# Down projection: own weight sums moved to dedicated buffers, fetched and added ahead of their steps, with new step plans

A Trainium2 kernel in Tile, reviewed for correctness before it was run.

## The reference

~~~python
import jax, jax.numpy as jnp
from jax import lax
import numpy as np
D_MODEL = 2048
BATCH = 1
SEQ = 256
DEPTH = 1
HEAD_DIM = 128
N_FOX = 6
N_SB = 6
N_MEM = 4
N_MEM_TOK = 256
D_FF = 5632
CONV_W = 3
BLOCK_Q = 128
N_BRANCH = 3
EPS = 1e-6
FOX_W = N_FOX * HEAD_DIM
SB_W = N_SB * HEAD_DIM
MEM_W = N_MEM * HEAD_DIM
IN_COLS = 3 * FOX_W + N_FOX + 3 * SB_W + MEM_W + N_BRANCH * D_MODEL
kernel_name = 'fox_stickbreak_memory_gated_hybrid'
def rms_norm(t, g):
    tf = t.astype(jnp.float32)
    y = tf * lax.rsqrt(jnp.mean(tf * tf, axis=-1, keepdims=True) + EPS)
    return (y * g.astype(jnp.float32)).astype(t.dtype)
def split_heads(t, n):
    b, s, _ = t.shape
    return t.reshape(b, s, n, HEAD_DIM).transpose(0, 2, 1, 3)
def merge_heads(t):
    b, h, s, d = t.shape
    return t.transpose(0, 2, 1, 3).reshape(b, s, h * d)
def to_blocks(t):
    b, h, s = t.shape[:3]
    nb = s // BLOCK_Q
    t = t.reshape((b, h, nb, BLOCK_Q) + t.shape[3:])
    return jnp.moveaxis(t, 2, 0)
def from_blocks(t):
    nb, b, h, q, d = t.shape
    return jnp.moveaxis(t, 0, 2).reshape(b, h, nb * q, d)
def forgetting_attention(q, k, v, log_f):
    s_len = q.shape[2]
    scale = HEAD_DIM ** -0.5
    c = jnp.cumsum(log_f, axis=-1)
    key_pos = jnp.arange(s_len)
    def block(args):
        q_blk, c_blk, i = args
        q_pos = i * BLOCK_Q + jnp.arange(BLOCK_Q)
        s = jnp.einsum('bhqd,bhkd->bhqk', q_blk, k).astype(jnp.float32) * scale
        s = s + c_blk[..., :, None] - c[..., None, :]
        s = jnp.where(key_pos[None, :] <= q_pos[:, None], s, -jnp.inf)
        p = jax.nn.softmax(s, axis=-1)
        return jnp.einsum('bhqk,bhkd->bhqd', p.astype(v.dtype), v)
    nb = s_len // BLOCK_Q
    out = lax.map(block, (to_blocks(q), to_blocks(c), jnp.arange(nb)))
    return from_blocks(out)
def stick_breaking_attention(q, k, v):
    s_len = q.shape[2]
    scale = HEAD_DIM ** -0.5
    key_pos = jnp.arange(s_len)
    def block(args):
        q_blk, i = args
        q_pos = i * BLOCK_Q + jnp.arange(BLOCK_Q)
        z = jnp.einsum('bhqd,bhkd->bhqk', q_blk, k).astype(jnp.float32) * scale
        before = key_pos[None, :] < q_pos[:, None]
        log_beta = jax.nn.log_sigmoid(z)
        log_1m = jnp.where(before, log_beta - z, 0.0)
        log_remain = lax.cumsum(log_1m, axis=log_1m.ndim - 1, reverse=True) - log_1m
        a = jnp.where(before, jnp.exp(log_beta + log_remain), 0.0)
        return jnp.einsum('bhqk,bhkd->bhqd', a.astype(v.dtype), v)
    nb = s_len // BLOCK_Q
    out = lax.map(block, (to_blocks(q), jnp.arange(nb)))
    return from_blocks(out)
def memory_attention(q, k, v):
    s = jnp.einsum('bhqd,bhmd->bhqm', q, k).astype(jnp.float32) * (HEAD_DIM ** -0.5)
    p = jax.nn.softmax(s, axis=-1)
    return jnp.einsum('bhqm,bhmd->bhqd', p.astype(v.dtype), v)
def causal_depthwise_conv(u, w, b):
    c = u.shape[-1]
    y = lax.conv_general_dilated(u, w[:, None, :], window_strides=(1,),
                                 padding=[(CONV_W - 1, 0)],
                                 dimension_numbers=('NWC', 'WIO', 'NWC'),
                                 feature_group_count=c)
    return y + b
def setup_inputs(seed: int = 0) -> dict:
    key = jax.random.key(seed)
    ks = jax.random.split(key, 24)
    f32 = jnp.float32
    nrm = lambda k, shape, fan_in: jax.random.normal(k, shape, f32) * (fan_in ** -0.5)
    gain = lambda k, shape: 1.0 + 0.05 * jax.random.normal(k, shape, f32)
    x = jax.random.normal(ks[0], (BATCH, SEQ, D_MODEL), f32)
    mem = jax.random.normal(ks[1], (BATCH, N_MEM_TOK, D_MODEL), f32)
    b_forget = (jnp.linspace(1.0, 6.0, N_FOX, dtype=f32)[None, :]
                + 0.1 * jax.random.normal(ks[4], (DEPTH, N_FOX), f32))
    return {
        'x': x,
        'mem': mem,
        'g_mix': gain(ks[2], (DEPTH, D_MODEL)),
        'w_in': nrm(ks[3], (DEPTH, D_MODEL, IN_COLS), D_MODEL),
        'b_forget': b_forget,
        'g_q_fox': gain(ks[5], (DEPTH, HEAD_DIM)),
        'g_k_fox': gain(ks[6], (DEPTH, HEAD_DIM)),
        'g_mem': gain(ks[7], (DEPTH, D_MODEL)),
        'w_mem_kv': nrm(ks[8], (DEPTH, D_MODEL, 2 * MEM_W), D_MODEL),
        'g_q_mem': gain(ks[9], (DEPTH, HEAD_DIM)),
        'g_k_mem': gain(ks[10], (DEPTH, HEAD_DIM)),
        'w_br_fox': nrm(ks[11], (DEPTH, FOX_W, D_MODEL), FOX_W),
        'w_br_sb': nrm(ks[12], (DEPTH, SB_W, D_MODEL), SB_W),
        'w_br_mem': nrm(ks[13], (DEPTH, MEM_W, D_MODEL), MEM_W),
        'b_gate': 0.01 * jax.random.normal(ks[14], (DEPTH, N_BRANCH, D_MODEL), f32),
        'w_out': nrm(ks[15], (DEPTH, D_MODEL, D_MODEL), D_MODEL),
        'g_ffn': gain(ks[16], (DEPTH, D_MODEL)),
        'w_up': nrm(ks[17], (DEPTH, D_MODEL, 2 * D_FF), D_MODEL),
        'conv_w': nrm(ks[18], (DEPTH, CONV_W, 2 * D_FF), CONV_W),
        'conv_b': 0.01 * jax.random.normal(ks[19], (DEPTH, 2 * D_FF), f32),
        'w_down': nrm(ks[20], (DEPTH, D_FF, D_MODEL), D_FF),
    }
def reference(x, mem, g_mix, w_in, b_forget, g_q_fox, g_k_fox, g_mem, w_mem_kv,
              g_q_mem, g_k_mem, w_br_fox, w_br_sb, w_br_mem, b_gate, w_out,
              g_ffn, w_up, conv_w, conv_b, w_down):
    b, s, _ = x.shape
    cuts = np.cumsum([FOX_W, FOX_W, FOX_W, N_FOX, SB_W, SB_W, SB_W, MEM_W]).tolist()
    for l in range(DEPTH):
        h = rms_norm(x, g_mix[l])
        proj = h @ w_in[l]
        fq, fk, fv, f_logit, sq, sk, sv, mq, gates = jnp.split(proj, cuts, axis=-1)
        qa = rms_norm(split_heads(fq, N_FOX), g_q_fox[l])
        ka = rms_norm(split_heads(fk, N_FOX), g_k_fox[l])
        va = split_heads(fv, N_FOX)
        log_f = jax.nn.log_sigmoid(f_logit.astype(jnp.float32) + b_forget[l].astype(jnp.float32))
        o_fox = merge_heads(forgetting_attention(qa, ka, va, log_f.transpose(0, 2, 1)))
        o_sb = merge_heads(stick_breaking_attention(split_heads(sq, N_SB), split_heads(sk, N_SB),
                                                    split_heads(sv, N_SB)))
        mkv = rms_norm(mem, g_mem[l]) @ w_mem_kv[l]
        mk, mv = jnp.split(mkv, 2, axis=-1)
        qm = rms_norm(split_heads(mq, N_MEM), g_q_mem[l])
        km = rms_norm(split_heads(mk, N_MEM), g_k_mem[l])
        o_mem = merge_heads(memory_attention(qm, km, split_heads(mv, N_MEM)))
        g = jax.nn.sigmoid(gates.reshape(b, s, N_BRANCH, D_MODEL) + b_gate[l])
        merged = (g[:, :, 0] * (o_fox @ w_br_fox[l])
                  + g[:, :, 1] * (o_sb @ w_br_sb[l])
                  + g[:, :, 2] * (o_mem @ w_br_mem[l]))
        x = x + merged @ w_out[l]
        h2 = rms_norm(x, g_ffn[l])
        u = causal_depthwise_conv(h2 @ w_up[l], conv_w[l], conv_b[l])
        u_gate, u_val = jnp.split(u, 2, axis=-1)
        x = x + (jax.nn.silu(u_gate) * u_val) @ w_down[l]
    return x
_drawn_inputs = setup_inputs
def setup_inputs(seed=0):
    import zlib
    import numpy as np
    out = dict(_drawn_inputs(seed))
    spreads = {}
    factors = {'g_q_fox': 6.513,
     'g_k_fox': 7.273,
     'g_mem': 8.0,
     'g_q_mem': 8.0,
     'g_k_mem': 8.0,
     'b_gate': 8.0,
     'conv_b': 29.339,
     'g_ffn': 5.923}
    for name, (base, spread) in spreads.items():
        noise = np.random.default_rng([zlib.crc32(name.encode()), seed]).standard_normal(out[name].shape)
        drawn = base * np.exp(spread * noise) if base else spread * noise
        out[name] = __import__('jax').numpy.asarray(drawn.astype(out[name].dtype))
    for name, factor in factors.items():
        out[name] = (out[name] * factor).astype(out[name].dtype)
    return out
~~~

## The kernel before

This version passed the check below.

Parts that the change does not touch are left out, as marked.

~~~python
from collections import deque
from contextlib import ExitStack
import concourse.bass as bass
import concourse.tile as tile
from concourse import mybir
from concourse.masks import make_identity
from concourse._compat import with_exitstack
F32 = mybir.dt.float32
F32R = mybir.dt.float32r
AF = mybir.ActivationFunctionType
ALU = mybir.AluOpType
AX = mybir.AxisListType
P = 128
S = 256
NT = S // P
D = 2048
KT = D // P
HD = 128
N_FOX, N_SB, N_MEM = 6, 6, 4
FOX_W, SB_W, MEM_W = N_FOX * HD, N_SB * HD, N_MEM * HD
D_FF = 5632
FT = D_FF // P
EPS = 1e-6
SCALE = HD ** -0.5
NEG = -3.0e38
C_LOGIT = 3 * FOX_W
C_SB = C_LOGIT + N_FOX
C_MQ = C_SB + 3 * SB_W
C_GATE = C_MQ + MEM_W
PIECE = 1024
WBUFS = 4
SBUFS = 4
BLOCKS = 14
WINDOW = 2
PLANS = ("eeee" + "sse" * 5 + "eee", "e" + "ssse" * 4 + "sss" + "ee")
OWN = {(0, 1), (0, 3), (0, 5), (0, 7), (0, 9), (1, 3), (1, 7), (1, 11)}
AHEAD = 2
GATE_PLANS = (("e" * 8, "essessee", "essessee"), ("eeesssee", "essessee", "essessee"))
GATE_SEVENS = 4
EARLY = (
    (0, 1, 1), (0, 1, 3), (0, 2, 1), (0, 2, 3), (1, 0, 1), (1, 0, 2), (1, 1, 1), (1, 1, 3), (1, 2, 1), (1, 2, 3),
    (0, 3, 1), (0, 3, 2), (1, 3, 0), (1, 3, 1), (1, 3, 2),
)
EARLY_AT = (4, 9, 14, 20, 26, 32, 38, 50, 56, 62, 68, 74, 80, 92, 94)
OUT_PLANS = ("eeesssee", "eessseee")
OUT_SEVENS = 3
NSEVEN = tuple(plan.count("s") for plan in PLANS)
NFORM = max(NSEVEN)
@with_exitstack
def hybrid_block(
    ctx: ExitStack,
    tc: tile.TileContext,
    x: bass.AP,
    mem: bass.AP,
    g_mix: bass.AP,
    w_in: bass.AP,
# ... lines 57 to 74 left out
):
    nc = tc.nc
    nc.scalar.preload_act_table_set("natural_log_exp_and_others")
    cst = ctx.enter_context(tc.tile_pool(name="cst", bufs=1))
    wp = ctx.enter_context(tc.tile_pool(name="wp", bufs=WBUFS))
    xt_pool = ctx.enter_context(tc.tile_pool(name="xt_pool", bufs=1))
    sm = ctx.enter_context(tc.tile_pool(name="sm", bufs=4))
    idle = cst.tile([P, 384], mybir.dt.bfloat16, name="idle")
    nc.vector.memset(idle, 0.0)
    sm_pad = sm.tile([P, 160], F32, tag="pad", bufs=1, name="sm_pad")
    nc.gpsimd.memset(sm_pad, 0.0)
    ppx = ctx.enter_context(ExitStack())
    pp = ppx.enter_context(tc.tile_pool(name="pp", bufs=8, space=bass.MemoryType.PSUM))
    xrs = ctx.enter_context(ExitStack())
    xrp = xrs.enter_context(tc.tile_pool(name="xrp", bufs=1, side="right", reuse_waits="tile"))
    dram = ctx.enter_context(tc.tile_pool(name="dram", bufs=1, space=bass.MemoryType.DRAM))
    pp2 = []
    def bank(name):
        if pp2:
            return two_banks(name)[:, 0]
        return pp.tile([P, 512], F32, tag="bank", name=name)
# ... lines 96 to 102 left out
    def later(gen):
        waiting.append(gen)
    def tick():
        if not pinned[0]:
            more_sums()
        while waiting and len(active) < window[0]:
            active.append([waiting.popleft(), 0])
        for a in list(active):
            if a[1] > 0:
# ... lines 112 to 119 left out
    def more_sums():
        since[0] += 1
        if since[0] in EARLY_AT:
            extras.append([early_sum(*early.pop(0)), 0])
        for a in list(extras):
            if a[1] > 0:
# ... lines 126 to 131 left out
    def until(*names):
        while not issued.issuperset(names):
            yield
    def finish():
# ... lines 136 to 141 left out
    def piece(src, a, n, name):
        raw = wp.tile([P, PIECE], F32, tag="raw", name=f"raw_{name}")
        hi = wp.tile([P, PIECE], F32R, tag="hi", bufs=SBUFS, name=f"hi_{name}")
        lo = wp.tile([P, PIECE], F32R, tag="lo", bufs=SBUFS, name=f"lo_{name}")
        m = a * n
        load = nc.sync.dma_start(raw[:, :m].rearrange("p (a n) -> p a n", a=a), src)
        if pinned[0] or in_order[0]:
            tc.keep_in_program_order(load)
        pin(nc.scalar.copy(hi[:, :m], raw[:, :m]))
        pin(nc.vector.tensor_tensor(lo[:, :m], raw[:, :m], hi[:, :m].bitcast(F32), ALU.subtract))
# ... lines 152 to 155 left out
    def passes(o, xk, t, wh, wl, first, last):
# ... lines 157 to 160 left out
        nc.tensor.matmul(o, lhsT=xh, rhs=wl, start=False, stop=last)
    def product(x_of, w, nk, n0, n, name):
        ps = [bank(f"{name}_{t}") for t in range(NT)]
        wv = w.rearrange("(k p) n -> p k n", p=P)
        for k in range(0, nk, 2):
            a = min(2, nk - k)
            wh, wl = piece(wv[:, k : k + a, n0 : n0 + n], a, n, f"{name}_{k}")
            order = [(j, t) for j in range(a) for t in range(NT)]
            if k + a == nk:
# ... lines 170 to 177 left out
    def transposed(dst, src, g, k, name, between=None):
# ... lines 179 to 194 left out
        if between:
            low(0)
            between()
            high(1)
        else:
            high(1)
            low(0)
        low(1)
    ident = cst.tile([P, P], F32, name="ident")
    make_identity(nc, ident)
    xres = xrp.tile([P, NT, D], F32, name="xres")
    xv = x[0].rearrange("(t p) d -> p t d", p=P)
    mv = mem[0].rearrange("(t p) d -> p t d", p=P)
    memres = xt_pool.tile([P, NT, D], F32, tag="xt", name="memres")
    def load_rows(q, srcs, name):
        n = sum(r for _, r in srcs)
        rows = cst.tile([n, P], F32, name=f"rows_{name}")
# ... lines 212 to 226 left out
    bfor = cst.tile([P, N_FOX], F32, name="bfor")
    ones = cst.tile([P, P], F32, name="ones")
    nc.gpsimd.memset(ones, 1.0)
    upto = cst.tile([P, P], F32, name="upto")
# ... lines 231 to 233 left out
    after = cst.tile([P, P], F32, name="after")
# ... lines 235 to 237 left out
    qscale = cst.tile([P, 1], F32, name="qscale")
    nc.vector.memset(qscale, SCALE)
    keep_busy(7)
    gmem_c = cst.tile([P, KT], F32, name="gmem_c")
    to_columns(rows_mem, gmem_c, "mem")
    gmix_c = cst.tile([P, 2 * KT + 4], F32, name="gmix_c")
# ... lines 244 to 246 left out
    gh = cst.tile([P, 4], F32, name="gh")
    taps = cst.tile([P, 4, 2 * FT], F32, name="taps")
    def constants():
# ... lines 250 to 260 left out
        to_columns(rows_mix, gmix_c, "mix")
        for c, s in enumerate((SCALE, 1.0, SCALE, 1.0)):
            nc.vector.tensor_scalar_mul(gh[:, c : c + 1], gmix_c[:, 2 * KT + c : 2 * KT + c + 1], s)
        yield
# ... lines 265 to 267 left out
    def rsqrt_mean(dst, ss, n, count, name):
        a = sm.tile([P, 16], F32, tag="nwa", name=f"nwa_{name}")
        t = sm.tile([P, 16], F32, tag="nwt", name=f"nwt_{name}")
        y = sm.tile([P, 16], F32, tag="nwy", name=f"nwy_{name}")
        a, t, y = a[:, :n], t[:, :n], y[:, :n]
        nc.vector.tensor_scalar(a, ss, 1.0 / count, EPS, ALU.mult, ALU.add)
        nc.scalar.activation(t, a, AF.Ln)
        nc.scalar.activation(y, t, AF.Exp, scale=-0.5)
# ... lines 276 to 278 left out
    def square_part(ss, src, n, name):
        for t in range(NT):
            junk = sm.tile([P, 512], F32, tag="junk", bufs=2, name=f"junk_{name}_{t}_{n}")
# ... lines 282 to 286 left out
    def row_rstd(dst, ss, name):
        tot = sm.tile([P, NT], F32, tag="tot", name=f"tot_{name}")
        nc.vector.tensor_reduce(tot, ss, AX.X, ALU.add)
        rsqrt_mean(dst, tot, NT, D, name)
    rstd = cst.tile([P, NT], F32, name="rstd")
    rstd_m = cst.tile([P, NT], F32, name="rstd_m")
    rstd_f = cst.tile([P, NT], F32, name="rstd_f")
    ssm = cst.tile([P, NT, 4], F32, name="ssm")
    ssx = cst.tile([P, NT, 4], F32, name="ssx")
    ssf = cst.tile([P, NT, 4], F32, name="ssf")
    mix = ctx.enter_context(ExitStack())
    op = mix.enter_context(tc.tile_pool(name="op", bufs=1))
    bp = mix.enter_context(tc.tile_pool(name="bp", bufs=BLOCKS))
    gp = mix.enter_context(tc.tile_pool(name="gp", bufs=4))
    def block(name, dt=F32):
        return bp.tile([P, 1024], dt, tag="blk", name=name)
# ... lines 303 to 305 left out
    def early_sum(nn, b, p):
        name = f"{nn}_{b}_{p}"
        w, c0 = (wv_in, C_GATE + b * D + nn * PIECE) if b < 3 else (wv_out, nn * PIECE)
        r = [block(f"r{j}_{name}") for j in range(2)]
        for j in range(2):
# ... lines 311 to 321 left out
        sums_of[nn, b, p] = [dram.tile([P, PIECE], F32, name=f"T{j}_{name}") for j in range(2)]
# ... lines 323 to 336 left out
    def norm_heads(ps, rs, name):
        y = plain_heads(ps, rs, name)
        ss = sm.tile([P, NT * 4], F32, tag="hss", name=f"hss_{name}")
        for t in range(NT):
            sq = sm.tile([P, 512], F32, tag="junk", bufs=2, name=f"sq_{name}_{t}")
# ... lines 342 to 345 left out
        r = sm.tile([P, NT * 4], F32, tag="hr", name=f"hr_{name}")
# ... lines 347 to 371 left out
    memT = op.tile([P, KT, 2 * S], F32R, tag="ot", name="memT")
# ... lines 373 to 398 left out
    for k in range(KT):
# ... lines 400 to 419 left out
        if k == 9:
            row_rstd(rstd_m, ssm, "m")
            xT = xt_pool.tile([P, KT, 2 * S], F32R, tag="xt", name="xT")
# ... lines 423 to 437 left out
    oT = op.tile([P, N_FOX + N_SB + N_MEM, 2 * S], F32R, tag="ot", name="oT")
    def softmax_rows(dst, src, name):
        nm = sm.tile([P, 1], F32, tag="nm", name=f"nm_{name}")
        nc.vector.tensor_reduce(nm, src, AX.X, ALU.max, negate=True)
        rs = sm.tile([P, 1], F32, tag="rs", name=f"rs_{name}")
# ... lines 443 to 456 left out
    gxp = gx.enter_context(tc.tile_pool(name="gx", bufs=1, side="right", reuse_waits="tile"))
    rbc = cst.tile([P, S], F32, name="rbc")
    nrstd = cst.tile([P, NT], F32, name="nrstd")
    FS3, FS1, FS2, FS4 = range(4)
    xf = [gxp.tile([P, 4, 2, P], F32R, name=f"xf{p}") for p in range(GATE_SEVENS)]
    def x_forms(p):
        flat = xT[:, 2 * p : 2 * p + 3].rearrange("p k s -> p (k s)").bitcast(F32)
        v = flat[:, :1024].rearrange("p (k l t q) -> p k l t q", k=2, l=2, t=NT)
        d = sm.tile([P, 512], F32, tag="junk", bufs=2, name=f"xd_{p}").rearrange("p (f l q) -> p f l q", f=2, l=2)
# ... lines 466 to 524 left out
    fl = cst.tile([P, NT, N_FOX], F32, name="fl")
# ... lines 526 to 530 left out
    lf = cst.tile([P, NT, N_FOX], F32, name="lf")
    ab = cst.tile([P, NT, N_FOX], F32, name="ab")
    cq = cst.tile([P, NT, N_FOX], F32, name="cq")
# ... lines 534 to 546 left out
    def fox_head(h):
# ... lines 548 to 556 left out
        A = bank(f"fa_{h}")
        B = bank(f"fb_{h}")
# ... lines 559 to 597 left out
    def sb_head(h):
# ... lines 599 to 602 left out
        Z = bank(f"z_{h}")
# ... lines 604 to 651 left out
    def load_1k(src, name):
        at = ring[0][turns[0] % len(ring[0])]
        turns[0] += 1
        if at == "w":
            raw = wp.tile([P, PIECE], F32, tag="raw", name=name)
# ... lines 657 to 660 left out
    def halves(src, name):
        n = src.shape[1]
        hi = wp.tile([P, PIECE], F32R, tag="hi", bufs=SBUFS, name=f"hi_{name}")
        lo = wp.tile([P, PIECE], F32R, tag="lo", bufs=SBUFS, name=f"lo_{name}")
# ... lines 665 to 675 left out
    def by_eight(p, src, X, name, first, last, A):
        w = {}
        def make(k):
            def prep():
                w[k] = halves(load_1k(src(k), f"raw_{name}_{k}"), f"{name}_{k}")
            return prep
# ... lines 682 to 695 left out
        return [(make(k0), (lambda: None) if last else use(k0)), (make(k1), close if last else use(k1))]
    def by_seven(p, src, X, Y, name, first, last, A, F, sums=None):
        k0, k1 = 2 * p, 2 * p + 1
        w, raw = {}, {}
# ... lines 700 to 722 left out
        def u1():
            triple(X[0], A(k1, 0), w["10"])
            triple(X[1], F(p, FS4), w["11"])
        def u2():
            triple(Y[2], F(p, FS1), w["T1"], first, last)
            triple(Y[3], F(p, FS3), w["T3"], first, last)
        def u3():
            triple(Y[1], F(p, FS2), w["T2"], first, last)
            triple(X[2], A(k1, 1), w["T4"])
        return [(p0, u0), (p1, u1), (p2, u2), (p3, u3)]
    gates = {}
    todo_at, g_steps = {}, []
    def behind(n, do):
        todo_at.setdefault(n, []).append(do)
    def gate_block(nn, b, plan, alone):
        name = f"g{nn}_{b}"
        src = lambda k: wv_in[:, k, C_GATE + b * D + nn * PIECE : C_GATE + b * D + (nn + 1) * PIECE]
        X, Y, bgs, gs = [], [], [], []
        s, ns = 0, plan.count("s")
        straight = list(range(KT // 2 - 1, ns - 1, -1))
        rs = lambda t: rstd[:, t : t + 1]
        nr = lambda t: nrstd[:, t : t + 1]
        stt = lambda o, i, r, c, op: pin(nc.vector.scalar_tensor_tensor(o, i, r, c, ALU.mult, op))
        tt = lambda o, i, c: pin(nc.vector.tensor_tensor(o, i, c, ALU.add))
        def bias():
            for n in range(2):
                n0 = nn * PIECE + n * 512
                bg = gp.tile([P, 512], F32, tag="bg", name=f"bg_{name}_{n}")
                keep(nc.sync.dma_start(bg, b_gate[0, b, n0 : n0 + 512].partition_broadcast(P)))
                bgs.append(bg)
        def gather():
            gs.extend(rows_of(block(f"{name}_{n}")) for n in range(2))
            e, f = (sm.tile([P, 512], F32, tag="junk", bufs=2, name=f"{c}_{name}") for c in "ef")
# ... lines 756 to 766 left out
        def evict():
            if not ns:
                gs.extend(rows_of(block(f"{name}_{n}")) for n in range(2))
            for t in range(NT):
                for n in range(2):
                    stt(gs[n][:, t], X[2 * t + n], rs(t), gs[n][:, t] if ns else bgs[n], ALU.add)
            gates[nn, b] = gs
        def curve(n):
            g = gates[nn, b][n]
            pin(nc.scalar.activation(g, g, AF.Sigmoid))
        for i, c in enumerate(plan):
            if c == "s":
                g_steps.extend(by_seven(s, src, X, Y, name, s == 0, s == ns - 1, x_of, xf_of, sums_of.get((nn, b, s))))
                s += 1
                if s == ns:
                    behind(len(g_steps) - 1, lambda: later(gather()))
            else:
                g_steps.extend(by_eight(straight.pop(0), src, X, name, i == 0, i == len(plan) - 1, x_of))
            if i == 0:
                behind(len(g_steps) - 1, bias)
        assert not straight
        end = len(g_steps) - 1
        behind(end, finish)
        behind(end if alone else end + 1, evict)
        for n in range(2):
            behind(end if alone else end + (5 if ns else 13) + n, lambda n=n: curve(n))
    def run_gates():
        for prep, _ in g_steps[:AHEAD]:
            prep()
        for i, (_, use) in enumerate(g_steps):
            if i + AHEAD < len(g_steps):
                g_steps[i + AHEAD][0]()
            use()
            for f in todo_at.pop(i, []):
                f()
            tick()
        assert not todo_at
        g_steps.clear()
    def first_pin():
# ... lines 806 to 808 left out
    def merged_fixed(acc, n):
        yield 2
        tps = []
        for pr in range(2):
            mT[2 * n + pr] = block(f"mT_{n}_{pr}", F32R).rearrange("p (j s) -> p j s", j=2)
            tps.append(bank(f"mt_{n}_{pr}"))
            for j in range(2):
                for t in range(NT):
# ... lines 817 to 819 left out
        for pr in range(2):
            tp = tps[pr].rearrange("p (j s) -> p j s", j=2)
            keep(nc.scalar.copy(mT[2 * n + pr][:, :, :S], tp))
            yield
            keep(
                nc.vector.tensor_tensor(
                    mT[2 * n + pr][:, :, S:], tp, mT[2 * n + pr][:, :, :S].bitcast(F32), ALU.subtract
# ... lines 827 to 846 left out
    for nn in range(2):
        for b in range(3):
            gate_block(nn, b, GATE_PLANS[nn][b], b == 2)
            if nn == 0 and b == 0:
                behind(len(g_steps) - 1, first_pin)
                behind(len(g_steps) - 1, more_raws)
        run_gates()
        pinned[0] = False
        if nn == 1:
            gx.close()
            xrs2 = ctx.enter_context(ExitStack())
            xrp2 = xrs2.enter_context(tc.tile_pool(name="xrp2", bufs=1, side="right", reuse_waits="tile"))
            xres = xrp2.tile([P, NT, D], F32, name="xagain")
            again = [slice(n * 512, (n + 1) * 512) for n in range(4)]
        for n in range(2 * nn, 2 * nn + 2):
            n0 = n * 512
            gate = [gates[nn, b][n % 2] for b in range(3)]
            acc = rows_of(block(f"acc_{n}"))
            for i, (w, k0, nk, b) in enumerate(branches):
                if nn == 1 and again:
                    c = again.pop(0)
                    nc.gpsimd.dma_start(xres[:, :, c], xv[:, :, c])
                for p in {(2, 1): (0,), (2, 2): (1,), (3, 0): (2,)}.get((n, i), ()):
                    m_forms(p)
                ps = product(lambda k: oT[:, k0 + k], w[0], nk, n0, 512, f"b{n}_{b}")
                for t in range(NT):
                    g = gate[b]
                    if i == 0:
                        nc.vector.tensor_tensor(acc[:, t], g[:, t], ps[t], ALU.mult)
                    else:
                        nc.vector.tensor_tensor(g[:, t], g[:, t], ps[t], ALU.mult)
                        nc.vector.tensor_tensor(acc[:, t], acc[:, t], g[:, t], ALU.add)
            later(merged_T(acc, n) if n % 2 == 0 else merged_fixed(acc, n))
    hT = xt_pool.tile([P, KT, 2 * S], F32R, tag="xt", name="hT")
    rb = sm.tile([P, 512], F32, tag="junk", bufs=2, name="rb")[:, :S].rearrange("p (t s) -> p t s", t=NT)
# ... lines 882 to 897 left out
    xkeep = [dram.tile([P, NT, 512], F32, name=f"xkeep{n}") for n in range(4)]
# ... lines 899 to 903 left out
    def out_block(nn, plan):
        name = f"o{nn}"
        src = lambda k: wv_out[:, k, nn * PIECE : (nn + 1) * PIECE]
        X, Y = [], []
        s, ns = 0, plan.count("s")
        straight = list(range(ns, KT // 2))
        xr = lambda t, n: xres[:, t, nn * PIECE + n * 512 : nn * PIECE + (n + 1) * 512]
        tt = lambda o, a, b, op=ALU.add: keep(nc.vector.tensor_tensor(o, a, b, op))
        e, f = [], []
        def part(j):
            if j == 0:
                e.append(sm.tile([P, 512], F32, tag="junk", bufs=2, name=f"e_{name}"))
                f.append(sm.tile([P, 512], F32, tag="junk", bufs=2, name=f"f_{name}"))
                keep(nc.scalar.copy(e[0], Y[0]))
                tt(xr(0, 0), xr(0, 0), Y[0])
                tt(e[0], e[0], Y[1])
            elif j == 1:
                tt(f[0], e[0], Y[2])
                tt(e[0], e[0], Y[3])
                tt(xr(0, 1), xr(0, 1), f[0], ALU.subtract)
            else:
                tt(xr(1, 0), xr(1, 0), e[0])
                tt(e[0], e[0], Y[2])
                tt(xr(1, 1), xr(1, 1), e[0], ALU.subtract)
        def results():
# ... lines 929 to 931 left out
            for n in range(2 * nn, 2 * nn + 2):
                nc.gpsimd.dma_start(xkeep[n], xres[:, :, n * 512 : (n + 1) * 512])
                later(hidden_T(n))
        for i, c in enumerate(plan):
            if c == "s":
                g_steps.extend(by_seven(s, src, X, Y, name, s == 0, s == ns - 1, m_of, mf_of, sums_of.get((nn, 3, s))))
                s += 1
                if s == ns:
                    for j in range(3):
                        behind(len(g_steps) - 1 + j, lambda j=j: part(j))
            else:
                g_steps.extend(by_eight(straight.pop(0), src, X, name, i == 0, i == len(plan) - 1, m_of))
        assert not straight
        behind(len(g_steps) - 1 if nn else len(g_steps), results)
    ring[0], turns[0] = "wbwbwbw", 0
    assert not early and not extras
    for nn in range(2):
        out_block(nn, OUT_PLANS[nn])
# ... lines 950 to 955 left out
    pp2.append(pp2x.enter_context(tc.tile_pool(name="pp2", bufs=4, space=bass.MemoryType.PSUM, reuse_waits="tile")))
    def two_banks(name):
        return pp2[0].tile([P, 2, 512], F32, tag="pair", name=name)
    ff = ctx.enter_context(tc.tile_pool(name="ff", bufs=1, reuse_waits="tile"))
    aT = ff.tile([P, FT, 2 * S], F32R, name="aT")
    side = ctx.enter_context(ExitStack())
    uv = ctx.enter_context(ExitStack())
    upv = w_up[0].rearrange("(k p) n -> p k n", p=P)
    dv = w_down[0].rearrange("(k p) n -> p k n", p=P)
    cps, ys = [], {}
    def conv_pool():
        assert not waiting and not active
        xrs2.close()
        sp = side.enter_context(tc.tile_pool(name="sp", bufs=2, reuse_waits="tile"))
        cp = uv.enter_context(tc.tile_pool(name="cp", bufs=4, side="right", reuse_waits="tile"))
        us = [cp.tile([P, 2, S + 2], F32, bufs=1, name=f"u{i}") for i in range(2)]
# ... lines 972 to 974 left out
    def scratch(name):
        return sm.tile([P, 512], F32, tag="junk", bufs=2, name=name).rearrange("p (i s) -> p i s", i=2)
    def conv(ps, f, s):
        cp, us, _ = cps
        u = us[f // 2 % 2]
        taps_of = lambda j, i: taps[:, j, s * FT + f + i : s * FT + f + i + 1]
        tail = f >= FT - 4 and s == 1
        cr = scratch(f"cr_{f}_{s}")
        nc.scalar.copy(cr, ps[:, :, S:])
# ... lines 984 to 987 left out
        y = cp.tile([P, 2, S], F32, tag="y", name=f"y_{f}_{s}")
# ... lines 989 to 997 left out
        if s == 0:
            nc.scalar.activation(y, y, AF.Silu)
            ys[f] = y
        else:
            g = ys.pop(f)
            nc.vector.tensor_tensor(g, g, y, ALU.mult)
            if tail:
# ... lines 1005 to 1009 left out
            nc.vector.tensor_tensor(a[:, :, S:], g, a[:, :, :S].bitcast(F32), ALU.subtract)
            ended.append(f)
            if f // 2 < NFORM:
                yield 1
# ... lines 1014 to 1016 left out
    def unsplit_forms(p, g, y):
        v = g.rearrange("p k (t q) -> p (k t) q", t=NT)
        r = y.rearrange("p k (t q) -> p (k t) q", t=NT)
        tt = nc.vector.tensor_tensor
        tt(r[:, :2], v[:, 0:4:3], v[:, 1:2].to_broadcast([P, 2, P]), ALU.subtract)
        nc.vector.scalar_tensor_tensor(r[:, FS2], r[:, FS1], -1.0, v[:, 0], ALU.mult, ALU.subtract)
        tt(r[:, FS4], r[:, FS2], v[:, 2], ALU.add)
        if p % 2 == 0:
            rforms[p // 2] = dram.tile([P, 2, 512], F32, name=f"rform{p}")
        nc.gpsimd.dma_start(rforms[p // 2][:, p % 2], y.rearrange("p k s -> p (k s)"))
    ended = []
    made = {}
    asked = [(nb, p) for nb in range(2) for p in range(NSEVEN[nb]) if (nb, p) not in OWN]
    def weight_sums(nb, p):
        n0 = nb * PIECE
        r = [
            cps[2].tile([P, 2, 512], F32, tag=f"r{j}", bufs=1 + j, name=f"r{j}_{nb}_{p}") for j in range(2)
        ]
        for j, n in ((1, 1), (1, 0), (0, 1), (0, 0)):
            tc.keep_in_program_order(
                nc.sync.dma_start(r[j][:, n], dv[:, 2 * p + j, n0 + n * 512 : n0 + (n + 1) * 512])
            )
            yield 1
# ... lines 1040 to 1046 left out
        made[nb, p] = [dram.tile([P, PIECE], F32, name=f"T{j}_{nb}_{p}") for j in range(2)]
        nc.gpsimd.dma_start(made[nb, p][1], r[0].rearrange("p b n -> p (b n)"))
        yield 1
        nc.gpsimd.dma_start(made[nb, p][0], r[1].rearrange("p b n -> p (b n)"))
    adding, n_ticks = [], [0]
    def add_on():
# ... lines 1053 to 1060 left out
    for f0 in range(0, FT, 4):
        for s in range(2):
            pairs = [two_banks(f"u{f0 + i}_{s}") for i in (0, 2)]
            c0 = s * D_FF + f0 * P
            for k in range(0, KT, 2):
                hi, lo = piece(upv[:, k : k + 2, c0 : c0 + 512], 2, 512, f"u{f0}_{s}_{k}")
                for j in range(2):
                    first, last = k + j == 0, k + j == KT - 1
                    for i, part in ((0, hi), (1, hi), (0, lo), (1, lo), (2, hi), (3, hi), (2, lo), (3, lo)):
                        ps = pairs[i // 2][:, i % 2]
                        c = slice(i * P, (i + 1) * P)
                        if part is hi:
                            nc.tensor.matmul(ps, lhsT=hi[:, j, c], rhs=hT[:, k + j, :], start=first, stop=False)
                        else:
                            nc.tensor.matmul(ps[:, :S], lhsT=lo[:, j, c], rhs=hT[:, k + j, :S], start=False, stop=last)
                n_ticks[0] += 1
                if asked and n_ticks[0] > 8 and n_ticks[0] % 9 == 2:
                    adding.append([weight_sums(*asked.pop(0)), 0])
                add_on()
                tick()
            if not cps:
                conv_pool()
            for i in (0, 2):
                later(conv(pairs[i // 2], f0 + i, s))
    assert not asked
    while adding:
        add_on()
    dn = []
    def down_pool():
        if not dn:
            assert len(cps) == 3 and len(ended) == FT // 2
            uv.close()
            side.close()
            dn.append(ctx.enter_context(tc.tile_pool(name="dn", bufs=4, side="right", reuse_waits="tile")))
        return dn[0]
    keep = tc.keep_in_program_order
    ov = out[0].rearrange("(t p) d -> p t d", p=P)
    sf = xt_pool.tile([P, 10, 3, 2, P], F32R, tag="xt", name="sf")
    def pieces_at(p):
        return aT[:, 2 * p : 2 * p + 2]
    def pieces_of(p):
        return pieces_at(p).rearrange("p k (l t q) -> p k l t q", l=2, t=NT)
    def form_of(p, f):
        if f == FS4:
            return pieces_of(p)[:, 0, :, 1]
        return sf[:, p % 10, f]
    turn = [0]
    def buffer(name):
        turn[0] += 1
        if turn[0] > 10 and turn[0] % 2 == 0:
            return down_pool().tile([P, PIECE], F32, tag="more", bufs=4, name=name)
        return wp.tile([P, PIECE], F32, tag="raw", name=name)
    def load(src, name):
        raw = buffer(f"raw_{name}")
        keep(nc.sync.dma_start(raw[:, : src.shape[1]], src))
        return raw
    def forms(i):
        p = 2 * i
        n = min(2, NFORM - p)
        raw = load(rforms[i][:, :n].rearrange("p a n -> p (a n)"), f"fr_{i}")
        r = raw.rearrange("p (a f q) -> p a f q", a=2, f=4)[:, :n]
        to = sf[:, p % 10 : p % 10 + n]
        last = aT[:, 2 * p : 2 * (p + n)].rearrange("p (a k) (l t q) -> p a k l t q", k=2, l=2, t=NT)[:, :, 0, :, 1]
        yield 2
        keep(nc.scalar.copy(to[:, :, :, 0], r[:, :, :3]))
        keep(nc.scalar.copy(last[:, :, 0], r[:, :, FS4]))
        yield
        keep(nc.vector.tensor_tensor(to[:, :, :, 1], r[:, :, :3], to[:, :, :, 0].bitcast(F32), ALU.subtract))
        keep(nc.vector.tensor_tensor(last[:, :, 1], r[:, :, FS4], last[:, :, 0].bitcast(F32), ALU.subtract))
        issued.update((f"forms{p}", f"forms{p + 1}"))
    def parts(src, name):
        n = src.shape[1]
        hi = wp.tile([P, PIECE], F32R, tag="hi", bufs=SBUFS, name=f"hi_{name}")
        lo = wp.tile([P, PIECE], F32R, tag="lo", bufs=SBUFS, name=f"lo_{name}")
        keep(nc.scalar.copy(hi[:, :n], src))
        keep(nc.vector.tensor_tensor(lo[:, :n], src, hi[:, :n].bitcast(F32), ALU.subtract))
        return [(hi[:, i : i + 512], lo[:, i : i + 512]) for i in range(0, n, 512)]
    def three(o, ah, al, w, first=False, last=False):
        nc.tensor.matmul(o, lhsT=ah, rhs=w[0], start=first, stop=False)
        nc.tensor.matmul(o, lhsT=al, rhs=w[0], start=False, stop=False)
        nc.tensor.matmul(o, lhsT=ah, rhs=w[1], start=False, stop=last)
    def a_of(k, t):
        a = aT[:, k]
        return a[:, t * P : (t + 1) * P], a[:, S + t * P : S + (t + 1) * P]
    def f_of(p, f):
        to = form_of(p, f)
        return to[:, 0], to[:, 1]
    steps = []
    def eight(p, n0, X, first, last):
        w = {}
        def make(k):
            def prep():
                w[k] = parts(load(dv[:, k, n0 : n0 + PIECE], f"d{n0}_{k}"), f"d{n0}_{k}")
            return prep
        def use(k):
            def run():
                for t in range(NT):
                    for n in range(2):
                        three(X()[t][n], *a_of(k, t), w[k][n], first and k == 2 * p)
            return run
        def close():
            for t in range(NT):
                for n in range(2):
                    for k in (2 * p, 2 * p + 1):
                        three(X()[t][n], *a_of(k, t), w[k][n], last=k == 2 * p + 1)
        k0, k1 = 2 * p, 2 * p + 1
        steps.append((make(k0), (lambda: None) if last else use(k0)))
        steps.append((make(k1), close if last else use(k1)))
    def seven(p, n0, X, Y, first, last):
        k0, k1 = 2 * p, 2 * p + 1
        name = f"{n0}_{p}"
        w, raw = {}, {}
        own = (n0 // PIECE, p) in OWN
        add = lambda o, i: keep(nc.vector.tensor_tensor(o, o, i, ALU.add))
        def p0():
            n = PIECE if own else 512
            raw[0] = load(dv[:, k0, n0 : n0 + n], f"s{n0}_{k0}")
            (w["00"],) = parts(raw[0][:, :512], f"s{n0}_{k0}")
        def p1():
            raw[1] = load(dv[:, k1, n0 : n0 + PIECE], f"s{n0}_{k1}")
            w["10"], w["11"] = parts(raw[1], f"s{n0}_{k1}")
            if own:
                add(raw[0][:, :512], raw[0][:, 512:])
                add(raw[0][:, 512:], raw[1][:, 512:])
                add(raw[1][:, 512:], raw[0][:, :512])
                add(raw[1][:, :512], raw[1][:, 512:])
        def p2():
            if not own:
                raw[0] = load(made[n0 // PIECE, p][1], f"t13_{name}")
                raw[1] = load(made[n0 // PIECE, p][0], f"t{name}")
            w["T1"], w["T3"] = parts(raw[0], f"t13_{name}")
        def p3():
            w["T4"], w["T2"] = parts(raw[1], f"t42_{name}")
        def u0():
            three(Y()[0], *a_of(k0, 0), w["00"], first, last)
        def u1():
            assert f"forms{p}" in issued
            three(X()[0][0], *a_of(k1, 0), w["10"])
            three(X()[0][1], *f_of(p, FS4), w["11"])
        def u2():
            three(Y()[2], *f_of(p, FS1), w["T1"], first, last)
            three(Y()[3], *f_of(p, FS3), w["T3"], first, last)
        def u3():
            three(Y()[1], *f_of(p, FS2), w["T2"], first, last)
            three(X()[1][0], *a_of(k1, 1), w["T4"])
        steps.extend(((p0, u0), (p1, u1), (p2, u2), (p3, u3)))
    xrows = {}
    def residual(nb):
        for t in range(NT):
            for n in range(2):
                xrows[nb, t, n] = down_pool().tile([P, 512], F32, tag="xr", name=f"xr_{nb}_{t}_{n}")
                nc.gpsimd.dma_start(xrows[nb, t, n], xkeep[2 * nb + n][:, t])
    def gather(nb, Y):
        yield 2
        xr = lambda t, n: xrows[nb, t, n]
        e, f = (sm.tile([P, 512], F32, tag="junk", bufs=2, name=f"{c}_{nb}") for c in "ef")
        tt = nc.vector.tensor_tensor
        keep(nc.scalar.copy(e, Y[0]))
        keep(tt(xr(0, 0), xr(0, 0), Y[0], ALU.add))
        keep(tt(e, e, Y[1], ALU.add))
        yield
        keep(tt(f, e, Y[2], ALU.add))
        keep(tt(e, e, Y[3], ALU.add))
        keep(tt(xr(0, 1), xr(0, 1), f, ALU.subtract))
        yield
        keep(tt(xr(1, 0), xr(1, 0), e, ALU.add))
        keep(tt(e, e, Y[2], ALU.add))
        keep(tt(xr(1, 1), xr(1, 1), e, ALU.subtract))
    banks = {}
    def start(nb):
# ... lines 1231 to 1233 left out
        else:
            pp2x.close()
            pp3 = ctx.enter_context(tc.tile_pool(name="pp3", bufs=8, space=bass.MemoryType.PSUM, reuse_waits="tile"))
            b = [pp3.tile([P, 512], F32, tag="bank", name=f"d{nb}_{i}") for i in range(8)]
            for i in (4, 5, 6):
                keep(nc.vector.memset(b[i][:, :1], 0.0))
        banks[nb] = [[b[2 * t + n] for n in range(2)] for t in range(NT)], b[4:]
    def results(nb):
        for t in range(NT):
            for n in range(2):
                parts_ = 2 if (nb, t, n) == (1, 1, 1) else 1
                for i in range(parts_):
                    w = 512 // parts_
                    oc = slice(i * w, (i + 1) * w)
                    xc = slice(nb * PIECE + n * 512 + i * w, nb * PIECE + n * 512 + (i + 1) * w)
                    xr = xrows[nb, t, n][:, oc]
                    keep(nc.vector.tensor_tensor(xr, xr, banks[nb][0][t][n][:, oc], ALU.add))
                    (nc.scalar if nb else nc.gpsimd).dma_start(ov[:, t, xc], xr)
    after_step = {}
    def at(n, do):
        after_step.setdefault(n, []).append(do)
    for nb, plan in enumerate(PLANS):
        n0 = nb * PIECE
        ns, s = plan.count("s"), 0
        X, Y = (lambda nb=nb: banks[nb][0]), (lambda nb=nb: banks[nb][1])
        straight = list(range(FT // 2 - 1, ns - 1, -1)) if nb else list(range(ns, FT // 2))
        n_done = 0
        if nb == 0:
            at(-1, lambda: start(0))
            for i in range(5):
                at((0, 3, 6, 13, 23)[i], lambda i=i: later(forms(i)))
        for i, c in enumerate(plan):
            if c == "s":
                seven(s, n0, X, Y, s == 0, s == ns - 1)
                if nb and s % 2 and s // 2 + 5 < (NFORM + 1) // 2:
                    at(len(steps), lambda i=s // 2 + 5: later(forms(i)))
                s += 1
                if s == ns:
                    at(len(steps) - 1, lambda nb=nb: later(gather(nb, banks[nb][1])))
            else:
                eight(straight.pop(0), n0, X, i == 0, i == len(plan) - 1)
                n_done += 1
                if n_done == 4:
                    at(len(steps) - 1, lambda nb=nb: residual(nb))
        assert s == ns and not straight
        at(len(steps) - 1, finish)
        at(len(steps) - 1, lambda nb=nb: results(nb))
        if nb == 0:
            at(len(steps) - 1, lambda: start(1))
    window[0] = 4
    for f in after_step.pop(-1):
        f()
    for prep, _ in steps[:AHEAD]:
        prep()
    for i, (_, use) in enumerate(steps):
        if i + AHEAD < len(steps):
            steps[i + AHEAD][0]()
        use()
        todo = after_step.pop(i, [])
        for f in todo:
            f()
        tick()
    finish()
_INS = [
    'x', 'mem', 'g_mix', 'w_in', 'b_forget', 'g_q_fox', 'g_k_fox', 'g_mem', 'w_mem_kv', 'g_q_mem', 'g_k_mem',
    'w_br_fox', 'w_br_sb', 'w_br_mem', 'b_gate', 'w_out', 'g_ffn', 'w_up', 'conv_w', 'conv_b', 'w_down',
]
_OUTS = [((1, 256, 2048), 'float32')]
def kernel(**inputs):
# ... lines 1303 to 1309 left out
    for name in _INS:
        a = _np.ascontiguousarray(inputs[name])
        arrays[f"in_{name}_dram"] = a
        args.append(nc.dram_tensor(f"in_{name}_dram", a.shape, _mybir.dt.from_np(a.dtype), kind="ExternalInput").ap())
    for i, (shape, dtype) in enumerate(_OUTS):
        dt = _mybir.dt.from_np(_np.dtype(dtype))
        args.append(nc.dram_tensor(f"out_{i}_dram", shape, dt, kind="ExternalOutput").ap())
    with _tile.TileContext(nc) as tc:
        hybrid_block(tc, *args)
    r = _run(nc, [arrays], core_ids=[0])
    got = tuple(r.results[0][f"out_{i}_dram"] for i in range(len(_OUTS)))
    return got[0]
~~~

## The change

The down projection's seven-product steps are divided into two kinds, spelled in `PLANS`: "f" fetches its weight sums from DRAM and "o" adds its own. An "o" step now loads its two weight rows `LEAD` steps early into an `own` buffer pair. It forms the sums out of place one step before it starts, in a `sum` buffer pair. This takes the additions off the path between load and split and replaces the alternating `raw`/`more` buffers with one role per tag.

~~~diff
--- before.py
+++ after.py
@@ -31,10 +31,10 @@
 WBUFS = 4
 SBUFS = 4
 BLOCKS = 14
 WINDOW = 2
-PLANS = ("eeee" + "sse" * 5 + "eee", "e" + "ssse" * 4 + "sss" + "ee")
-OWN = {(0, 1), (0, 3), (0, 5), (0, 7), (0, 9), (1, 3), (1, 7), (1, 11)}
+PLANS = ("eeeee" + "fofe" + "ofe" * 3 + "o" + "eee", "e" + "offe" * 4 + "off" + "ee")
+LEAD = 4
 AHEAD = 2
 GATE_PLANS = (("e" * 8, "essessee", "essessee"), ("eeesssee", "essessee", "essessee"))
 GATE_SEVENS = 4
 EARLY = (
@@ -43,9 +43,10 @@
 )
 EARLY_AT = (4, 9, 14, 20, 26, 32, 38, 50, 56, 62, 68, 74, 80, 92, 94)
 OUT_PLANS = ("eeesssee", "eessseee")
 OUT_SEVENS = 3
-NSEVEN = tuple(plan.count("s") for plan in PLANS)
+KINDS = tuple(plan.replace("e", "") for plan in PLANS)
+NSEVEN = tuple(len(kinds) for kinds in KINDS)
 NFORM = max(NSEVEN)
 @with_exitstack
 def hybrid_block(
     ctx: ExitStack,
@@ -1025,9 +1026,9 @@
             rforms[p // 2] = dram.tile([P, 2, 512], F32, name=f"rform{p}")
         nc.gpsimd.dma_start(rforms[p // 2][:, p % 2], y.rearrange("p k s -> p (k s)"))
     ended = []
     made = {}
-    asked = [(nb, p) for nb in range(2) for p in range(NSEVEN[nb]) if (nb, p) not in OWN]
+    asked = [(nb, p) for nb in range(2) for p in range(NSEVEN[nb]) if KINDS[nb][p] == "f"]
     def weight_sums(nb, p):
         n0 = nb * PIECE
         r = [
             cps[2].tile([P, 2, 512], F32, tag=f"r{j}", bufs=1 + j, name=f"r{j}_{nb}_{p}") for j in range(2)
@@ -1103,16 +1104,14 @@
     def form_of(p, f):
         if f == FS4:
             return pieces_of(p)[:, 0, :, 1]
         return sf[:, p % 10, f]
-    turn = [0]
-    def buffer(name):
-        turn[0] += 1
-        if turn[0] > 10 and turn[0] % 2 == 0:
-            return down_pool().tile([P, PIECE], F32, tag="more", bufs=4, name=name)
-        return wp.tile([P, PIECE], F32, tag="raw", name=name)
-    def load(src, name):
-        raw = buffer(f"raw_{name}")
+    def buffer(name, kind):
+        if kind == "raw":
+            return wp.tile([P, PIECE], F32, tag="raw", name=name)
+        return down_pool().tile([P, PIECE], F32, tag=kind, bufs=2, name=name)
+    def load(src, name, kind="raw"):
+        raw = buffer(f"raw_{name}", kind)
         keep(nc.sync.dma_start(raw[:, : src.shape[1]], src))
         return raw
     def forms(i):
         p = 2 * i
@@ -1144,9 +1143,9 @@
         return a[:, t * P : (t + 1) * P], a[:, S + t * P : S + (t + 1) * P]
     def f_of(p, f):
         to = form_of(p, f)
         return to[:, 0], to[:, 1]
-    steps = []
+    steps, before = [], {}
     def eight(p, n0, X, first, last):
         w = {}
         def make(k):
             def prep():
@@ -1169,29 +1168,38 @@
     def seven(p, n0, X, Y, first, last):
         k0, k1 = 2 * p, 2 * p + 1
         name = f"{n0}_{p}"
         w, raw = {}, {}
-        own = (n0 // PIECE, p) in OWN
-        add = lambda o, i: keep(nc.vector.tensor_tensor(o, o, i, ALU.add))
+        own = KINDS[n0 // PIECE][p] == "o"
+        def fetch():
+            for j, k in enumerate((k0, k1)):
+                raw[j] = load(dv[:, k, n0 : n0 + PIECE], f"s{n0}_{k}", "own")
+        def sums():
+            for j in (2, 3):
+                raw[j] = buffer(f"t{j}_{name}", "sum")
+            add = lambda o, a, b: keep(nc.vector.tensor_tensor(o, a, b, ALU.add))
+            add(raw[2][:, :512], raw[0][:, :512], raw[0][:, 512:])
+            add(raw[2][:, 512:], raw[0][:, 512:], raw[1][:, 512:])
+            add(raw[3][:, 512:], raw[1][:, 512:], raw[2][:, :512])
+            add(raw[3][:, :512], raw[1][:, :512], raw[3][:, 512:])
+        if own:
+            before.setdefault(len(steps) - LEAD, []).append(fetch)
+            before.setdefault(len(steps) - 1, []).append(sums)
         def p0():
-            n = PIECE if own else 512
-            raw[0] = load(dv[:, k0, n0 : n0 + n], f"s{n0}_{k0}")
+            if not own:
+                raw[0] = load(dv[:, k0, n0 : n0 + 512], f"s{n0}_{k0}")
             (w["00"],) = parts(raw[0][:, :512], f"s{n0}_{k0}")
         def p1():
-            raw[1] = load(dv[:, k1, n0 : n0 + PIECE], f"s{n0}_{k1}")
+            if not own:
+                raw[1] = load(dv[:, k1, n0 : n0 + PIECE], f"s{n0}_{k1}")
             w["10"], w["11"] = parts(raw[1], f"s{n0}_{k1}")
-            if own:
-                add(raw[0][:, :512], raw[0][:, 512:])
-                add(raw[0][:, 512:], raw[1][:, 512:])
-                add(raw[1][:, 512:], raw[0][:, :512])
-                add(raw[1][:, :512], raw[1][:, 512:])
         def p2():
             if not own:
-                raw[0] = load(made[n0 // PIECE, p][1], f"t13_{name}")
-                raw[1] = load(made[n0 // PIECE, p][0], f"t{name}")
-            w["T1"], w["T3"] = parts(raw[0], f"t13_{name}")
+                raw[2] = load(made[n0 // PIECE, p][1], f"t13_{name}", "sum")
+                raw[3] = load(made[n0 // PIECE, p][0], f"t42_{name}", "sum")
+            w["T1"], w["T3"] = parts(raw[2], f"t13_{name}")
         def p3():
-            w["T4"], w["T2"] = parts(raw[1], f"t42_{name}")
+            w["T4"], w["T2"] = parts(raw[3], f"t42_{name}")
         def u0():
             three(Y()[0], *a_of(k0, 0), w["00"], first, last)
         def u1():
             assert f"forms{p}" in issued
@@ -1253,18 +1261,18 @@
     def at(n, do):
         after_step.setdefault(n, []).append(do)
     for nb, plan in enumerate(PLANS):
         n0 = nb * PIECE
-        ns, s = plan.count("s"), 0
+        ns, s = NSEVEN[nb], 0
         X, Y = (lambda nb=nb: banks[nb][0]), (lambda nb=nb: banks[nb][1])
         straight = list(range(FT // 2 - 1, ns - 1, -1)) if nb else list(range(ns, FT // 2))
         n_done = 0
         if nb == 0:
             at(-1, lambda: start(0))
             for i in range(5):
                 at((0, 3, 6, 13, 23)[i], lambda i=i: later(forms(i)))
         for i, c in enumerate(plan):
-            if c == "s":
+            if c != "e":
                 seven(s, n0, X, Y, s == 0, s == ns - 1)
                 if nb and s % 2 and s // 2 + 5 < (NFORM + 1) // 2:
                     at(len(steps), lambda i=s // 2 + 5: later(forms(i)))
                 s += 1
@@ -1282,13 +1290,17 @@
             at(len(steps) - 1, lambda: start(1))
     window[0] = 4
     for f in after_step.pop(-1):
         f()
-    for prep, _ in steps[:AHEAD]:
-        prep()
+    def prepare(j):
+        for f in before.pop(j, []):
+            f()
+        steps[j][0]()
+    for j in range(AHEAD):
+        prepare(j)
     for i, (_, use) in enumerate(steps):
         if i + AHEAD < len(steps):
-            steps[i + AHEAD][0]()
+            prepare(i + AHEAD)
         use()
         todo = after_step.pop(i, [])
         for f in todo:
             f()
~~~

## The check

The check is the build for the chip, then a run in the instruction-level simulator with its race detector on. The run must end, and the outputs must be finite and agree with the reference within bounds. The ways it can end:

A. it passes
B. a data race: two accesses to the same memory (SBUF, PSUM or DRAM) that nothing orders, a PSUM bank conflict among them
C. a semaphore race: a wait that different increments can meet, or an increment or clear that is not ordered with a wait and can change what the wait sees
D. deadlock or hang: instructions wait on each other for ever, whether the build finds the cycle, the simulator stops, or the run times out
E. NaN or inf turns up in an output or on the way
F. wrong values: finite, but they differ from the reference by more than the check allows
G. a read of memory that was never written or still holds another tile's data, or an access out of bounds
H. the build refuses the kernel: no space, an operand or instruction that the hardware rules do not allow, or a check of the builder such as low-precision accumulation
I. the chip stops the program with an error

## The review, before the run

**Plans and indices.** Plan 0 has 12 "e" and 10 others. Plan 1 has 7 and 15. Both give 22 pairs = `FT // 2`. `KINDS[0]` is "fofofofofo" and `KINDS[1]` is "off" five times, so 15 sums are asked for. The w_up loop makes 11·2·8 = 176 ticks. The test `n_ticks[0] % 9 == 2` above 8 gives 19 openings, so `assert not asked` holds and every "f" finds its `made` entry.

**Algebra.** T1 = w00+w01, T3 = w01+w11, T2 = w11+T1 and T4 = w10+T2, as in the old in-place adds. `raw[2]` holds T1|T3 and `raw[3]` holds T4|T2, which is what `p2` and `p3` split. `raw[1]` is no longer overwritten, so `w["10"]` and `w["11"]` are right.

**Pool opening and space.** `residual(0)` opens `dn` after step 7. The first `fetch` is at `before[10]`, run in trip i=8, so the pool is open. The old code opened it no later, so the `ended` assertion is safe. `own` 2×4 KiB plus `sum` 2×4 KiB equals the old `more` 4×4 KiB.

**Forms.** Pair 0 needs its forms at step 11 and pair 8 at step 49. The loads are queued at 0, 3, 6, 13 and 23, which is early enough. Slot reuse `p % 10` in the second half is unchanged.

**`raw` slots.** Every `raw` load is split at once, except a form load, which is held for about four ticks. Four slots cover that.

**`own` slots.** In half 0 the "o" steps start at 14, 24, 34, 44 and 54, and are fetched at 10, 20, 30, 40 and 50. Each pair is last read by `p1`, one step after its start. The first "o" of half 1 starts at 66 and is fetched at 62. No overlap.

**`sum` slots.** This tag has `bufs=2`, and every user takes both slots. An "f" step starting at j writes both in `p2` (j+2), reads `raw[2]` there, and reads `raw[3]` only in `p3` (j+3). An "o" starting at j' writes both in `sums`, registered at `before[j'-1]`. `prepare` runs the `before` entries first and `steps[j][0]()` second.

Where an "e" separates "f" from "o", `sums` comes two preparations after the old `p3`, which is safe. All of half 1 is like that, as are the later "o" steps of half 0. The opening "fofe" has no "e" between its first two letters:

- Five "e" take steps 0–9. Pair 0 ("f") takes 10–13. Pair 1 ("o") starts at 14.
- `prepare(12)` loads pair 0's `raw[2]` and `raw[3]`. Both `sum` slots are taken, and only `raw[2]` is split.
- `prepare(13)` first runs pair 1's `sums`. The new `raw[2]` can take the old `raw[2]`'s slot. The third add, `add(raw[3][:, 512:], raw[1][:, 512:], raw[2][:, :512])`, is the new `raw[3]`'s first write and needs the other slot.
- That slot belongs to pair 0's `raw[3]`. Its readers come afterwards in the same `prepare(13)`: `w["T4"], w["T2"] = parts(raw[3], ...)`.

The release waits for all readers, including the `lo` subtraction on VectorE. That subtraction and the add both pass through `keep`, which is `tc.keep_in_program_order`, on the same engine. The add therefore precedes the subtraction while waiting for the slot the subtraction frees. ScalarE's `hi` copy can still run but does not free the tile. No third slot exists, and the new `raw[2]` is not split until `prepare(16)`. The cycle closes on itself and should be found while slots are assigned at build.

The only escape would be `keep_in_program_order` letting a later kept instruction overtake a blocked one. Its name and its use throughout this phase argue against that.

**Races and numerics.** Tile orders all the accesses involved. The new sums differ from the old only in destination. No read of unwritten bytes was found: the "f" loads of 512 columns are split over 512 only.

**Least trust:** the `sum` pair at the first "fo" of plan 0, in `prepare(13)`.

Chances: A 8%, B 1%, C 1%, D 85%, E 0.5%, F 1%, G 1.5%, H 1.5%, I 0.5%.

Forecast: D

## The result

The version deadlocked.

~~~text
DeadlockException: Deadlock detected!
Tile xr_1_0_0_13415 (needed by I-13416, InstDMACopy from kernel.py::1220) is waiting for a slot of tag 'xr' of pool 'dn' (bufs=4); all of that tag's slots are held by xr_0_0_0_12028, xr_0_0_1_12030, xr_0_1_0_12032, xr_0_1_1_12034.
Tile raw_s0_6_12176 (needed by I-12177, InstDMACopy from kernel.py::1114) is waiting for a slot of tag 'own' of pool 'dn' (bufs=2); all of that tag's slots are held by raw_s0_2_12038, raw_s0_3_12040.
Tile t3_0_1_12094 (needed by I-12097, InstTensorTensor from kernel.py::1179) is waiting for a slot of tag 'sum' of pool 'dn' (bufs=2); all of that tag's slots are held by raw_t42_0_0_12082, t2_0_1_12093.
If the tiles on a line above must be live at the same time, raise bufs= for their tag or give some of them another tag.
  line 1329, in kernel: with _tile.TileContext(nc) as tc:
~~~

## The repair

A later version passed the same check. Against the failing version:

~~~diff
--- before.py
+++ after.py
@@ -1159,37 +1159,37 @@
             return run
         def close():
             for t in range(NT):
                 for n in range(2):
                     for k in (2 * p, 2 * p + 1):
                         three(X()[t][n], *a_of(k, t), w[k][n], last=k == 2 * p + 1)
         k0, k1 = 2 * p, 2 * p + 1
         steps.append((make(k0), (lambda: None) if last else use(k0)))
         steps.append((make(k1), close if last else use(k1)))
-    def seven(p, n0, X, Y, first, last):
+    def seven(p, n0, X, Y, first, last, early):
         k0, k1 = 2 * p, 2 * p + 1
         name = f"{n0}_{p}"
         w, raw = {}, {}
         own = KINDS[n0 // PIECE][p] == "o"
         def fetch():
             for j, k in enumerate((k0, k1)):
                 raw[j] = load(dv[:, k, n0 : n0 + PIECE], f"s{n0}_{k}", "own")
         def sums():
             for j in (2, 3):
                 raw[j] = buffer(f"t{j}_{name}", "sum")
             add = lambda o, a, b: keep(nc.vector.tensor_tensor(o, a, b, ALU.add))
             add(raw[2][:, :512], raw[0][:, :512], raw[0][:, 512:])
             add(raw[2][:, 512:], raw[0][:, 512:], raw[1][:, 512:])
             add(raw[3][:, 512:], raw[1][:, 512:], raw[2][:, :512])
             add(raw[3][:, :512], raw[1][:, :512], raw[3][:, 512:])
         if own:
             before.setdefault(len(steps) - LEAD, []).append(fetch)
-            before.setdefault(len(steps) - 1, []).append(sums)
+            before.setdefault(len(steps) - early, []).append(sums)
         def p0():
             if not own:
                 raw[0] = load(dv[:, k0, n0 : n0 + 512], f"s{n0}_{k0}")
             (w["00"],) = parts(raw[0][:, :512], f"s{n0}_{k0}")
         def p1():
             if not own:
                 raw[1] = load(dv[:, k1, n0 : n0 + PIECE], f"s{n0}_{k1}")
             w["10"], w["11"] = parts(raw[1], f"s{n0}_{k1}")
         def p2():
@@ -1266,19 +1266,19 @@
         X, Y = (lambda nb=nb: banks[nb][0]), (lambda nb=nb: banks[nb][1])
         straight = list(range(FT // 2 - 1, ns - 1, -1)) if nb else list(range(ns, FT // 2))
         n_done = 0
         if nb == 0:
             at(-1, lambda: start(0))
             for i in range(5):
                 at((0, 3, 6, 13, 23)[i], lambda i=i: later(forms(i)))
         for i, c in enumerate(plan):
             if c != "e":
-                seven(s, n0, X, Y, s == 0, s == ns - 1)
+                seven(s, n0, X, Y, s == 0, s == ns - 1, int(plan[i - 1] == "e"))
                 if nb and s % 2 and s // 2 + 5 < (NFORM + 1) // 2:
                     at(len(steps), lambda i=s // 2 + 5: later(forms(i)))
                 s += 1
                 if s == ns:
                     at(len(steps) - 1, lambda nb=nb: later(gather(nb, banks[nb][1])))
             else:
                 eight(straight.pop(0), n0, X, i == 0, i == len(plan) - 1)
                 n_done += 1
                 if n_done == 4:
~~~

## Which parts matter

Each of these was run through the same check:

- the repair without its part at lines 1186 to 1186 (from `before.setdefault(len(steps) - 1, []).append(sums)`) of the failing version: deadlocked, as before

## Why

The fault is the moment at which an "o" step's sums are queued, set by `before.setdefault(len(steps) - 1, []).append(sums)`. It combines with `prepare`, which runs the `before` entries first and `steps[j][0]()` second.

Plan 0 begins "eeeee" + "fofe". An "e" takes two steps and any other letter four. The five "e" fill steps 0 to 9, pair 0 ("f") fills 10 to 13, and pair 1 ("o") starts at 14. Pair 1's `sums` is therefore registered at `before[13]`, and step 13's own preparation is pair 0's `p3`.

The code order around the `sum` tag, which has `bufs=2`, is:

1. `prepare(12)`, pair 0's `p2`, loads `raw[2]` and `raw[3]`. Both slots are taken. Only `raw[2]` is split here.
2. `prepare(13)` runs pair 1's `sums` first. The first add writes the tile named `t2_0_1`, which takes the slot freed by pair 0's `raw[2]`.
3. The third add, `add(raw[3][:, 512:], raw[1][:, 512:], raw[2][:, :512])`, is the first write of `t3_0_1` and needs the other slot.
4. Only then does `prepare(13)` reach pair 0's `p3`, with `w["T4"], w["T2"] = parts(raw[3], f"t42_{name}")`, the readers of that other slot's tile.

The waiter is thus earlier in code than the readers that would release the holder. The third add and the `lo` subtraction inside `parts` are both VectorE instructions wrapped in `keep`, that is `tc.keep_in_program_order`. The subtraction stays behind the add, and the add waits for a slot that only the subtraction's completion frees.

The message says this: `t3_0_1` waits for a `sum` slot, held by `raw_t42_0_0` and `t2_0_1`. The names decode directly: `t{j}_{n0}_{p}` with j=3, n0=0, p=1, and pair 0's `t42` load. Line 1179, counted back from line 1186, is the `add` lambda, so it covers all four adds. The first write of the `t3` tile is the third.

The other two lines of the message follow from this one. `raw_s0_6` is the first `own` load of pair 3, the next "o". It needs a slot held by pair 1's `raw_s0_2` or `raw_s0_3`. The blocked adds and pair 1's later splits read those tiles. `xr_1_0_0` belongs to `residual(1)`. Its slots are held by the rows of half 0, which leave only in `results(0)`. The repair gives neither tag more slots, and it passes.

The repair passes `int(plan[i - 1] == "e")` as `early` and registers `sums` at `len(steps) - early`. For the one "o" that directly follows an "f", this is `before[14]`. Pair 0's `p3` in `prepare(13)` is then coded before the adds that reuse its slot. The sums are still in time: pair 1's `p2` first reads them in `prepare(16)`, and `p0` and `p1` need only `raw[0]` and `raw[1]`. Every other "o" in both plans follows an "e", keeps `early` = 1, and is unchanged.

This cures the cycle: the reads now come before the reuse, with the same two slots. The repair without its line 1186 deadlocked as before, so that line is necessary. The new parameter of `seven` and the new argument at its call only carry the value to it. The repair shown has no other lines.

The evidence does not settle whether the build would have succeeded with a third `sum` buffer, or with the kept order lifted from these adds. Both are not run.

## On a chip

The build stopped, so no program reached a chip. If this order were emitted with its waits, VectorE would hang: the Trainium skill's TensorE page calls its queue strict FIFO, and the add at the head would wait for the subtraction queued behind it. Without the wait, by the code, the third and fourth adds would overwrite pair 0's T2 and T4 sums before the `lo` subtraction reads them, giving wrong values.

## The review in hindsight

The review was right in both letter and place. The deciding step was to write out the step numbers at "fofe", the only spot where "o" follows "f" with no "e" between, and to read the order inside `prepare`. From "`prepare` runs the `before` entries first" it followed that pair 1's adds are coded ahead of pair 0's `p3`.

It then counted the two `sum` slots and named the third add as the first write that finds none. The tool names the same tile and the same holder, pair 0's `t42` load. It also saw that `keep` stops the freeing subtraction from passing the add. Its claim that the spots with an "e" between are safe is borne out by the repair, which leaves them alone and passes.

It did not foretell the `own` and `xr` lines of the message. These are consequences, and its slot count for `own` is not contradicted by them. One remark, that ScalarE's `hi` copy "can still run", is not tested by the runs, and the conclusion does not depend on it.

## What to carry to other kernels

When work for a step is moved earlier in a pipelined schedule, list for each tag the last read of the old tile and the first write of the new one in code order, at every adjacency that the plan strings contain. If the new write is coded before the old read and the tag has no spare slot, keeping both in program order on one engine turns this into a deadlock. Check the one irregular neighbour in the plan first: here every "o" but one followed an "e", and the exception alone failed. In a message with several waiters, start from the one whose holder's readers lie just behind it in the code, since the others may only be queued behind it.
